# A change to a kernel

A Trainium2 kernel in raw Bass. Each change is traced through the code before it is run; then its result is given, and at the end why.

## The inputs

From the reference program:

~~~python
D_MODEL = 1024
BATCH = 1
SEQ = 512
DEPTH = 1
GRID_W = 64
CTX_LEN = 256
EPS = 1e-6
NA_HEADS = 8
HEAD_DIM = 64
NA_WIDTH = NA_HEADS * HEAD_DIM
NA_ROWS = 8
NA_COLS = 16
ROPE_THETA = 10000.0
SSD_HEADS = 8
SSD_HEAD_DIM = 64
SSD_WIDTH = SSD_HEADS * SSD_HEAD_DIM
SSD_GROUPS = 2
SSD_STATE = 128
SSD_CONV = 3
SSD_CHUNK = 128
GN = SSD_GROUPS * SSD_STATE
XBC_WIDTH = SSD_WIDTH + 2 * GN
MIX_WIDTH = NA_WIDTH + SSD_WIDTH
IN_WIDTH = 3 * NA_WIDTH + SSD_WIDTH + XBC_WIDTH + 2 * SSD_HEADS
D_FF = 2816
FFN_CONV = 3
N_MIXERS = 2
ATT_Q_HEADS = 16
ATT_KV_HEADS = 4
ATT_GROUP = ATT_Q_HEADS // ATT_KV_HEADS
ATT_HEAD_DIM = 64
WINDOW = 128
ATT_BLOCK = 128
REL_BUCKETS = 32
REL_MAX_DIST = 128
RET_HEADS = 4
RET_QK_DIM = D_MODEL // RET_HEADS
RET_V_DIM = 2 * RET_QK_DIM
RET_CHUNK = 128
ROPE_BASE = 10000.0
FFN_HIDDEN = -(-8 * D_MODEL // (3 * 256)) * 256
_drawn_inputs = setup_inputs
def setup_inputs(seed=0):
    out = dict(first_inputs(seed))
    for name, value in second_inputs(seed + 1).items():
        if name != "x":
            out[name + "_2"] = value
    return out
def setup_inputs(seed=0):
    import zlib
    import numpy as np
    out = dict(_drawn_inputs(seed))
    spreads = {}
    factors = {'ctx': 17.372,
     'rpb': 7.085,
     'ssd_conv_b': 8.0,
     'ssd_d': 8.0,
     'ffn_conv_b': 8.0,
     'att_sink_2': 8.0,
     'mix_norm_pre_2': 4.493,
     'mix_norm_post_2': 3.291,
     'ffn_norm_pre_2': 3.019,
     'ffn_norm_post_2': 4.415,
     'c_ctx': 5.075}
    for name, (base, spread) in spreads.items():
        noise = np.random.default_rng([zlib.crc32(name.encode()), seed]).standard_normal(out[name].shape)
        drawn = base * np.exp(spread * noise) if base else spread * noise
        out[name] = __import__('jax').numpy.asarray(drawn.astype(out[name].dtype))
    for name, factor in factors.items():
        out[name] = (out[name] * factor).astype(out[name].dtype)
    return out
~~~

## The kernel

This version passes the check below. Parts that the changes do not touch are left out, as marked.

~~~python
from contextlib import ExitStack
import concourse.bass as bass
import numpy as np
from concourse import mybir
ALU = mybir.AluOpType
ACT = mybir.ActivationFunctionType
F32 = mybir.dt.float32
F32R = mybir.dt.float32r
AX_X = mybir.AxisListType.X
P = 128
D = 1024
DC = D // P
S = 512
CTX = 256
ROWS = 8
# ... lines 16 to 21 left out
QH = 16
BUCKETS, MAX_DIST, WINDOW = 32, 128, 128
NEG = -1e30
BLK = 2048
B_IN, B_OUT, B_UP, B_DOWN = 0, 12, 16, 38
B_QKV, B_O, B_UP2, B_DOWN2, B_END = 49, 55, 59, 81, 92
# ... lines 28 to 72 left out
def build(nc, T):
    es = ExitStack()
    with es:
# ... lines 76 to 79 left out
        ps = [es.enter_context(nc.psum_tensor(f"bank{i}", [P, 512], F32)) for i in range(8)]
        w_raw = [sb(f"w_raw{s}", [P, BLK]) for s in range(2)]
        w_hi = [sb(f"w_hi{s}", [P, BLK], F32R) for s in range(2)]
        w_lo = [sb(f"w_lo{s}", [P, BLK], F32R) for s in range(2)]
        h_hi = sb("h_hi", [P, DC, S], F32R)
        h_lo = sb("h_lo", [P, DC, S], F32R)
        ada = sb("ada_ring", [P, 2 * BLK])
# ... lines 87 to 98 left out
        def view(tensor, at, *dims):
            v = tensor[:, at:at + int(np.prod(dims))]
            if len(dims) == 2:
                return v.rearrange("p (a b) -> p a b", b=dims[1])
            if len(dims) == 3:
                return v.rearrange("p (a b c) -> p a b c", b=dims[1], c=dims[2])
            return v
        def view4(tensor, at, a, b, c):
            return tensor[:, at:at + a * b * c].rearrange("p (a b c) -> p a b c", b=b, c=c)
        def A(at, *dims):
            return view(arena, at, *dims)
        def par_(name, rows=P):
            return par[0:rows, PCOL[name][0]:PCOL[name][0] + PCOL[name][1]]
        def con_(name):
            return con[:, CCOL[name][0]:CCOL[name][0] + CCOL[name][1]]
        ident, trif, trib, ones = con_("ident"), con_("trif"), con_("trib"), con_("ones")
# ... lines 115 to 122 left out
        neg_max, row_sum, row_inv, sink_e = (view(small, 192 + 16 * k, 16) for k in range(4))
        neg_a = small[:, 368:384]
        neg_sink, sink_in, ctx_top = view(small, 256, 16), view(small, 272, 16), view(small, 288, 16)
# ... lines 126 to 134 left out
        hi_done, lo_done = sem("hi_done"), sem("lo_done")
        half_used = sem("half_used")
        tile_free = sem("tile_free")
# ... lines 138 to 160 left out
        at2 = {n: sem(f"att2_{n}") for n in ("scores", "nmax", "probs", "sinkin", "sinke", "rinv", "norm",
                                              "ptr", "pt_act", "pt_dve", "pv", "ohi", "olo")}
        sd = {n: sem(f"ssd_{n}") for n in ("tr", "tok", "cs", "col", "wend", "xw", "st", "stf", "cb", "cbf", "bc",
                                           "dmin", "dexp", "e", "bcf", "m", "y", "yf", "yz", "sq", "mean", "root", "yn", "hi", "lo")}
        brow_dram = nc.dram_tensor("bias_rows", (16, 512), F32, kind="Internal").ap()
        copies_dram = nc.dram_tensor("bias_copies", (16, P, 512), F32, kind="Internal").ap()
        block = es.enter_context(nc.Block())
        row_slot = [ada[:, 0:BLK], ada[:, BLK:], A(A_ACC1, BLK), A(A_ACC1 + BLK, BLK)]
        X, XR, HC = A(A_X, DC, S), A(A_XR, DC, S), A(A_HCTX, DC, CTX)
# ... lines 170 to 191 left out
        def load_ada(eng, src, c, off=0):
# ... lines 193 to 195 left out
        def load_block(sp, b, off=0, wait_pe=False):
            if b >= 2 or not isinstance(off, int):
                sp.wait_ge(lo_done, (b - 1) + off)
                if wait_pe:
                    sp.wait_ge(half_used, 2 * (b - 1))
            src = T["w"][bass.ds(b + off, 1)].rearrange("a p n -> p (a n)")
            sp.dma_start(w_raw[b % 2][:], src).then_inc(raw_in[b % 2], 16)
        def high(act, b, off=0, used=None):
            act.wait_ge(raw_in[b % 2], 16 * (b // 2 + 1) + off * 8)
            if b >= 2:
                act.wait_ge(half_used, 2 * (b - 1 if used is None else used) + 2 * off)
            nc.scalar.activation(w_hi[b % 2][:], w_raw[b % 2][:], ACT.Copy).then_inc(hi_done, 1)
        def low(pool, b, off=0, used=None):
            pool.wait_ge(hi_done, b + 1 + off)
            if b >= 2:
                pool.wait_ge(half_used, 2 * (b - 1 if used is None else used) + 2 * off)
            for q in range(4):
                part = slice(q * 512, q * 512 + 512)
                last = nc.gpsimd.tensor_tensor(w_lo[b % 2][:, part], w_raw[b % 2][:, part], w_hi[b % 2][:, part], ALU.subtract)
            last.then_inc(lo_done, 1)
        def chunk_products(b, ft, bank, k, first=0, final=DC - 1):
            hi, lo = (w[b % 2][:, :].rearrange("p (f k n) -> p f k n", f=2, k=DC) for w in (w_hi, w_lo))
            for m, (w, x) in enumerate(((hi, h_hi), (hi, h_lo), (lo, h_hi))):
                last = nc.tensor.matmul(bank[:, :], w[:, ft, k, :], x[:, k, :], start=k == first and m == 0, stop=k == final and m == 2)
            return last
        def products(pe, b, ft, bank, off=0):
# ... lines 222 to 246 left out
        def down_products(pe, b, off, gslot, bank_free=None):
# ... lines 248 to 291 left out
        def squares(act, r, c, src, buf, n=S, scale=1.0):
# ... lines 293 to 308 left out
        def mean(pe, r, buf, bank, n=S):
# ... lines 310 to 325 left out
        def sqrt_table():
            nc.scalar.activation(warm, con_("eps"), ACT.Sqrt)
        def root(act, r, bank, n=S, eps="eps"):
# ... lines 329 to 333 left out
        def spread(pe, r, bank, n=S, of=None):
# ... lines 335 to 352 left out
        def normalise(dve, m, src, xn, hb, bank, aside=None):
# ... lines 354 to 371 left out
        y_part, y_inverse, y_mean = small[:, 336:344], small[:, 344:348], small[:, 348:352]
        x_part, x_inverse, x_mean = small[:, 352:360], small[:, 360:364], small[:, 364:368]
        wdt_ready, hctx_scaled, xr_done, v2_done, v2_free, mod2_ready, wdt_h = map(sem, (
            "wdt_ready", "hctx_scaled", "xr_done", "v2_done", "v2_free", "mod2_ready", "wdt_h"))
        F_OUT, F_UP, F_QKV, F_UP2 = 24, 32, 76, 88
# ... lines 377 to 389 left out
        for c in range(0, 6, 2):
            src = [(bT, k * 128) if k < 4 else (bcT, (k - 4) * 128) for k in (c, c + 1)]
# ... lines 392 to 396 left out
        NG = 16
        TURN1 = (4, 5, 6, 3)
        prob1, pt1 = [A(at, 512) for at in A_PROB], [A(at, 4, 256) for at in A_PT]
        def attention1_pe(pe, turns):
            s = at1
            def scores(G, odd):
                j, t, u = G // 4, G % 4, 2 * G + odd
                if u >= 3:
                    pe.wait_ge(s["probs"], u - 2)
                q = q1[:, j, odd, t * 128:(t + 1) * 128]
                nc.tensor.matmul(ps[u % 3][:, 0:256], q, tokens(kT[:, j, :], KEY_COL[t], 32), start=True, stop=True)
                nc.tensor.matmul(ps[u % 3][:, 256:512], q, kcT[:, j, :], start=True, stop=True).then_inc(s["scores"], 1)
            def turn(G, odd):
# ... lines 410 to 415 left out
                for kb in range(4):
                    part = slice(kb * 128, (kb + 1) * 128)
# ... lines 418 to 439 left out
        def out1(G, odd):
            j, t = G // 4, G % 4
            rows, at = slice(64 * odd, 64 * odd + 64), 128 * odd
            hi, lo = (h[rows, j:j + 1, :].rearrange("p a (r t c) -> p (a t) r c", r=ROWS, t=4)[:, t] for h in (h_hi, h_lo))
            return hi, lo, ps[7][rows, at:at + 128].rearrange("p (r c) -> p r c", r=ROWS)
        def attention1_act(act, turns):
            s = at1
            def exp(G, odd):
                u = 2 * G + odd
                act.wait_ge(s["nmax"], u + 1)
                if u >= 4:
                    act.wait_ge(s["ptr"], u - 3)
                nc.scalar.activation(prob1[u % 4], ps[u % 3][:, :], ACT.Exp, scale=-1.0, bias=neg_max[:, u % 16:u % 16 + 1],
                                     accum_out=row_sum[:, u % 16:u % 16 + 1]).then_inc(s["probs"], 1)
# ... lines 454 to 462 left out
            def out_high(G):
                act.wait_ge(s["pv"], G + 1)
                for odd in range(2):
                    hi, lo, src = out1(G, odd)
# ... lines 467 to 477 left out
        def attention1_dve(dve, turns):
            s = at1
            def top(G, odd):
                j, t, u = G // 4, G % 4, 2 * G + odd
                local = ps[u % 3][:, 0:256].rearrange("p (r c) -> p r c", r=ROWS)
                at, col = VAR_AT[VARIANT[t]], slice(u % 16, u % 16 + 1)
                dve.wait_ge(s["scores"], u + 1)
                nc.vector.tensor_tensor(local, local, mask[:, VARIANT[t]], ALU.add).then_inc(s["top"], 1)
                nc.vector.tensor_reduce(ctx_top[:, col], ps[u % 3][:, 256:512], AX_X, ALU.min).then_inc(s["top"], 1)
                dve.wait_ge(s["top"], 2 * u + 2)
                nc.vector.tensor_tensor_reduce(out=local, in0=local, in1=bias_w[:, :, 2 * j + odd, at:at + 32], scale=-1.0,
                                               scalar=ctx_top[:, col], op0=ALU.add, op1=ALU.min,
                                               accum_out=neg_max[:, col]).then_inc(s["nmax"], 1)
# ... lines 491 to 494 left out
            def out_low(G):
                for odd in range(2):
                    dve.wait_ge(s["ohi"], 2 * G + odd + 1)
                    hi, lo, src = out1(G, odd)
                    nc.vector.tensor_tensor(lo, src, hi, ALU.subtract).then_inc(s["olo"], 1)
            for G in turns:
# ... lines 501 to 507 left out
                if G in (5, 7, 9, 11):
                    q = (G - 5) // 2
                    if q == 0:
                        dve.wait_ge(hi_done, B_OUT + 2)
                    part = slice(q * 512, q * 512 + 512)
                    last = nc.vector.tensor_tensor(w_lo[1][:, part], w_raw[1][:, part], w_hi[1][:, part], ALU.subtract)
                    if q == 3:
                        last.then_inc(lo_done, 1)
        def attention1_pool(pool):
            s = at1
            for u in range(2 * NG):
                pool.wait_ge(s["rinv"], u // 2 + 1)
                nc.gpsimd.tensor_scalar(prob1[u % 4], prob1[u % 4], row_inv[:, u % 16:u % 16 + 1], 1.0,
                                        ALU.mult, ALU.mult).then_inc(s["norm"], 1)
        NG = 16
# ... lines 523 to 536 stand in the diff
                u = 4 * G + hq
# ... lines 538 to 566 stand in the diff
                if G >= 2:
                    weigh(G - 2)
                if 1 <= G <= NG:
                    turn(G - 1, 0)
                    turn(G - 1, 1)
                if G < NG:
                    scores(G, 2)
                if 1 <= G <= NG:
                    turn(G - 1, 2)
# ... lines 576 to 582 stand in the diff
                u = 4 * G + hq
                act.wait_ge(s["nmax"], u + 1)
# ... lines 585 to 591 stand in the diff
                u = 4 * G + hq
                act.wait_ge(s["ptr"], u + 1)
# ... lines 594 to 610 stand in the diff
                    out_high(G - 2)
# ... lines 612 to 618 stand in the diff
                if G < NG:
# ... lines 620 to 628 stand in the diff
                dve.wait_ge(s["scores"], u + 1)
# ... lines 630 to 636 stand in the diff
                four, g = slice(4 * (G % 4), 4 * (G % 4) + 4), G // 4
                dve.wait_ge(s["nmax"], 4 * G + 4)
                nc.vector.tensor_tensor(sink_in[:, four], neg_max[:, four], par_("sink")[:, 4 * g:4 * g + 4], ALU.add)\
                    .then_inc(s["sinkin"], 1)
            def inverse(G):
                four = slice(4 * (G % 4), 4 * (G % 4) + 4)
                dve.wait_ge(s["sinke"], G + 1)
# ... lines 644 to 672 stand in the diff
                if G < NG:
                    top(G, 3)
                    sink_input(G)
        def attention2_pool(pool):
            s = at2
            for G in range(NG):
                g, t, lo, hi = span2(G)
                pool.wait_ge(s["rinv"], G + 1)
                for hq in range(4):
# ... lines 682 to 687 stand in the diff
        x_dt = [A(A_XDT + 512 * u, 512) for u in range(4)]
        c_exp = [A(A_CS + 1024 * u, 8, 128) for u in range(4)]
# ... lines 690 to 702 left out
        def ssd_pool():
            pool = nc.gpsimd
            pool.wait_ge(at1["pv"], NG)
# ... lines 706 to 727 left out
        def ssd_pe(pe):
            pe.wait_ge(at1["olo"], 2 * NG)
# ... lines 730 to 738 left out
            def sums(c):
                if c:
                    pe.wait_ge(sd["cb"], 2 * c)
                for g in range(2):
                    last = nc.tensor.matmul(ps[0][:, g * 128:(g + 1) * 128], chunk_of(bT, c)[:, g], chunk_of(cT, c)[:, g],
                                            start=True, stop=True)
                last.then_inc(sd["cb"], 1)
                for d in range(2):
                    n = 2 * c + d
                    if n >= 2:
                        pe.wait_ge(sd["dmin"], n - 1)
                    for h in range(HEADS):
                        col = dtok[:, c, 16 + 8 * d + h:17 + 8 * d + h]
                        last = nc.tensor.matmul(ps[1 + 2 * d + h // 4][:, (h % 4) * 128:(h % 4 + 1) * 128],
                                                col.to_broadcast([P, P]), tri[d], start=True, stop=True)
                    last.then_inc(sd["bc"], 1)
            def outputs(c):
                pe.wait_ge(sd["m"], 2 * c + 2)
                pe.wait_ge(sd["cbf"], 2 * c + 2)
                if c >= 2:
                    pe.wait_ge(sd["yf"], c - 1)
                for h in range(HEADS):
                    hp, hh = h // 2, h % 2
                    out = ps[5 + c % 2][64 * hh:64 * hh + 64, hp * 128:(hp + 1) * 128]
                    cols = slice(h * 64, h * 64 + 64)
                    for d in range(2):
                        u = 2 * (c % 2) + d
                        nc.tensor.matmul(out, hin[:, 4 * d + c, cols], c_exp[u][:, h, :], start=d == 0, stop=False)
                        last = nc.tensor.matmul(out, x_dt[u][:, cols], decay[u][:, h, :], start=False, stop=d == 1)
                last.then_inc(sd["y"], 1)
            def y_mean(c):
                pe.wait_ge(sd["sq"], c + 1)
                for f in range(4):
                    last = nc.tensor.matmul(ps[7][:, c:c + 1], y_sq[:, f, :], con_("mean512")[:, 0:1], start=f == 0, stop=f == 3)
# ... lines 773 to 786 stand in the diff
                last = nc.tensor.matmul(ps[7][:, t * P:(t + 1) * P], y_root[:, t:t + 1].to_broadcast([P, P]), ident, start=True, stop=True)
            last.then_inc(sd["root"], 1)
        def ssd_act(act):
            for n in range(9):
                if n < 8:
# ... lines 792 to 795 left out
                    for half in range(2):
                        last = nc.scalar.activation(ex[d][:, 4 * half:4 * half + 4, :].rearrange("p a b -> p (a b)"),
                                                    ps[1 + 2 * d + half][:, :], ACT.Exp)
                    last.then_inc(sd["e"], 1)
                if n:
                    act.wait_ge(sd["dmin"], n)
# ... lines 802 to 807 stand in the diff
            nc.scalar.activation(y_root, ps[7][:, 0:4], ACT.Sqrt, bias=con_("eps")).then_inc(sd["root"], 1)
            for hp in range(4):
                act.wait_ge(sd["yn"], hp + 1)
                nc.scalar.activation(h_hi[:, 4 + hp, :], xsT[:, hp, :], ACT.Copy).then_inc(sd["hi"], 1)
# ... lines 812 to 816 left out
        def ssd_dve(dve, link):
# ... lines 818 to 831 left out
            def exponents(n):
                c, d = n // 2, n % 2
                if d == 0:
                    dve.wait_ge(sd["cb"], 2 * c + 1)
# ... lines 836 to 841 left out
                    last.then_inc(sd["cb"], 1)
# ... lines 843 to 850 left out
                nc.vector.tensor_scalar(decay[n % 4], decay[n % 4], 0.0, None, ALU.min).then_inc(sd["dmin"], 1)
            def factors(n):
                c, d = n // 2, n % 2
                dve.wait_ge(sd["dexp"], n + 1)
                cb = cbm[c % 2][:, 2 * d:2 * d + 2, :].unsqueeze(2).to_broadcast([P, 2, 4, 128])
# ... lines 856 to 887 left out
        def _(sp):
# ... lines 889 to 907 left out
            load_block(sp, 2, wait_pe=True)
            load_block(sp, 3, wait_pe=True)
            sp.wait_ge(brow_sb, 1)
            sp.dma_start(brow_dram, brow).then_inc(brow_out, 16)
            for b in range(4, 11):
                load_block(sp, b, wait_pe=b - 2 < 7)
            sp.wait_ge(ada_used, 24)
            for r in range(ROWS):
                sp.dma_start(ada[16 * r:16 * r + 16, 0:3072], T["rpb"][:, (7 - r) * NA_HEADS * WT:(15 - r) * NA_HEADS * WT]).then_inc(bias_in, 16)
            sp.dma_start(ada[:, 3072:3840], T["mask"]).then_inc(bias_in, 16)
            src = bass.AP(tensor=brow_dram.tensor, offset=0, ap=[[512, QH], [0, P], [1, 512]])
            sp.wait_ge(brow_out, 16)
            sp.dma_start(copies_dram, src).then_inc(copies_out, 16)
# ... lines 921 to 937 left out
            load_block(sp, 50)
            sp.wait_ge(mod2_ready, 1)
            sp.wait_ge(g_split, 11)
            def load_bias2(g):
                src = bass.AP(tensor=copies_dram.tensor, offset=4 * g * 512 * P + P - 1, ap=[[511, P], [512 * P, 4], [1, 384]])
                sp.dma_start(b2[:, g % 2], src).then_inc(bias2_in[g % 2], 16)
            sp.wait_ge(copies_out, 16)
            load_bias2(0)
            load_bias2(1)
            with sp.Fori(0, 3) as i:
                for u in range(2):
                    load_block(sp, 51 + u, 2 * i)
            load_block(sp, 57)
            load_block(sp, 58)
            for g in (2, 3):
                sp.wait_ge(at2["nmax"], 16 * (g - 1))
                load_bias2(g)
            with sp.Fori(0, 16) as i:
                for u in range(2):
                    load_block(sp, 59 + u, 2 * i)
            load_block(sp, 91)
            for t in range(4):
# ... lines 960 to 965 left out
        def _(pool):
# ... lines 967 to 987 left out
            low(pool, B_DOWN + 8)
            low(pool, B_DOWN + 9)
            for f in range(3):
                plain_sum(f)
            low(pool, B_DOWN + 10)
            plain_sum(3)
            plain_sum(4)
            low(pool, B_QKV)
            plain_sum(5)
# ... lines 997 to 1003 stand in the diff
            low(pool, 59, used=56)
            low(pool, 60, used=57)
# ... lines 1006 to 1010 left out
            low(pool, 61)
# ... lines 1012 to 1016 left out
        def _(pe):
# ... lines 1018 to 1039 left out
            def ctx_product(n, off=0):
                raw = w_raw[(n // 2) % 2][:, :].rearrange("p (f k n) -> p f k n", f=2, k=DC)
                if n >= 2:
                    pe.wait_ge(ctx_free, n - 1 + off)
# ... lines 1044 to 1048 left out
            def w_in_tile(n, off=0, ctx=True):
                pe.wait_ge(tile_free, n - 3 + off)
# ... lines 1051 to 1105 left out
            pe.wait_ge(tile_free, 22)
            attention1_pe(pe, range(1))
            w_in_tile(23, ctx=False)
            pe.wait_ge(tile_free, 23)
# ... lines 1110 to 1113 left out
            def tiles(b0, f0, turns):
                with pe.Fori(0, turns) as i:
                    for n in range(4):
                        pe.wait_ge(tile_free, f0 + n - 3 + 4 * i)
                        products(pe, b0 + n // 2, n % 2, ps[n], 2 * i)
            def last_turn(b, f):
                for n in (0, 1):
                    pe.wait_ge(tile_free, f + n - 3)
                    products(pe, b, n, ps[n])
                pe.wait_ge(tile_free, f)
                pe.wait_ge(lo_done, b + 2)
                for k in range(4):
                    for ft in (0, 1):
                        last = chunk_products(b + 1, ft, ps[2 + ft], k)
                last.then_inc(low_chunks_read, 1)
                for ft in (0, 1):
# ... lines 1130 to 1139 stand in the diff
                for t in (0, 1):
                    pe.wait_ge(g_split, g0 + t + 1)
# ... lines 1142 to 1148 left out
                pe.wait_ge(lo_done, b0 + 8)
# ... lines 1150 to 1156 left out
                for f in range(2, DC):
                    b = b0 + 7 + f // 2
                    if f % 2 == 0:
                        pe.wait_ge(lo_done, b + 1)
                    for k in range(DC):
                        last = chunk_products(b, f % 2, ps[f], k, None, DC - 1)
                        if f == DC - 1 and k == 5:
                            mean_head(pe, r, SQ2, 4)
# ... lines 1165 to 1171 stand in the diff
                    last = chunk_products(B_OUT, ft, ps[ft], k)
                    if k == DC - 1:
                        last.then_inc(half_used, 1)
            for k in range(DC):
                last = nc.tensor.matmul(ps[5 + k // 4][:, k % 4 * P:(k % 4 + 1) * P], silu_c2[:, k:k + 1].to_broadcast([P, P]), ident,
                                        start=True, stop=True)
            last.then_inc(row2_done, 1)
            for ft in (0, 1):
                for k in range(4, DC):
                    last = chunk_products(B_OUT + 1, ft, ps[2 + ft], k)
# ... lines 1182 to 1186 left out
            pe.wait_ge(tile_free, F_UP)
# ... lines 1188 to 1200 left out
            def one_tile(b0, f0, n):
                pe.wait_ge(tile_free, f0 + n - 3)
                products(pe, b0 + n // 2, n % 2, ps[n % 4])
# ... lines 1204 to 1212 left out
            one_tile(B_QKV, F_QKV, 4)
            one_tile(B_QKV, F_QKV, 5)
            for f in range(4, DC):
                turn_residual(f)
            one_tile(B_QKV, F_QKV, 6)
            one_tile(B_QKV, F_QKV, 7)
            for j in range(4):
                pe.wait_ge(xrt_out, (5, 6, 8, 8)[j])
                for f in range(4):
                    at = 4 * (j % 2) + f
# ... lines 1223 to 1229 stand in the diff
                for f in range(2):
# ... lines 1231 to 1240 stand in the diff
                    w = row_weights(B_O + j)
                    for k in range(2):
# ... lines 1243 to 1246 left out
                pe.wait_ge(lo_done, B_O + 4)
                last_rows(pe, (B_O + 2, B_O + 3), (4, 6))
# ... lines 1249 to 1252 left out
            def lead_turned():
# ... lines 1254 to 1265 left out
                pe.wait_ge(lo_done, B_UP2 + 1)
# ... lines 1267 to 1274 left out
                pe.wait_ge(lo_done, B_UP2 + 2)
# ... lines 1276 to 1279 left out
            def down_rows(b0, g0, bank_free):
                pe.wait_ge(g_split, g0 + 1)
                pe.wait_ge(lo_done, b0 + 1)
                w = row_weights(b0)
                for ts in ((2, 3), (0, 1)):
                    if ts[0] == 0:
                        pe.wait_ge(tile_free, bank_free)
# ... lines 1287 to 1315 left out
        def _(act):
# ... lines 1317 to 1342 left out
            for c in range(DC):
                nc.scalar.activation(HC[:, c, :], HC[:, c, :], ACT.Identity, bias=mod1[:, c, 1:2],
                                     scale=gain1[:, c, 1:2]).then_inc(hctx_ready, 1)
            taps = 0
            for n, (kind, j) in enumerate(KINDS):
# ... lines 1348 to 1351 left out
                if kind in ("xs", "b", "c"):
# ... lines 1353 to 1356 left out
                    for dst, src, buf, made, summed in todo:
# ... lines 1358 to 1361 left out
                        nc.scalar.activation(buf, src, ACT.Identity, bias=conv[:, 3, m:m + 1],
                                             scale=conv[:, 1, m:m + 1]).then_inc(tap_done, 1)
# ... lines 1364 to 1386 left out
                if kind == "q":
# ... lines 1388 to 1390 left out
                    for q in range(4):
                        to, of = slice(32 * q, 32 * q + 32), slice(32 * (q ^ 1), 32 * (q ^ 1) + 32)
# ... lines 1393 to 1413 left out
            def gate(b0, f0, conv_taps, u, i=0):
                act.wait_ge(tile_free, f0 + 2 * u - 2 + 4 * i)
                act.wait_ge(half_used, 2 * b0 + 2 * u + 1 + 4 * i)
                buf, bank = HB2[:, u % 2, :], ps[2 * (u % 2)]
                if conv_taps:
                    j = 2 * i + u
                    nc.scalar.activation(buf, bank[:, :], ACT.Identity, bias=fconv[:, 3, bass.ds(j, 1)],
                                         scale=fconv[:, 1, bass.ds(j, 1)]).then_inc(tap_done, 1)
# ... lines 1422 to 1493 left out
            def residual_root():
                act.wait_ge(res_mean, 1)
                nc.scalar.activation(res_col, ps[4][:, 4:8], ACT.Sqrt, bias=con_("eps")).then_inc(res_root, 1)
            affine(act, 2, lambda c: gain3[:, c:c + 1], lambda c: mod2[:, c:c + 1], XN2, HB2, residual_root)
            def qk_highs(n):
                act.wait_ge(half_used, 2 * B_QKV + n + 1)
                if n < 2:
                    for k in range(4):
                        to, of = slice(64 * (k % 2), 64 * (k % 2) + 64), slice(64 * (k // 2), 64 * (k // 2) + 64)
                        last = nc.scalar.activation(k2[to, 2 * n + k // 2, 0, :], ps[n % 4][of, :], ACT.Copy)
                else:
                    for k in range(2):
                        last = nc.scalar.activation(q2[0:64, 2 * (n - 4) + k, :], ps[n % 4][64 * k:64 * k + 64, :], ACT.Copy, scale=0.125)
                last.then_inc(qk_high, 1)
# ... lines 1508 to 1518 left out
            high(act, 53)
            qk_highs(5)
            for f in range(4, DC):
                residual_rows(f)
            qk_highs(6)
            high(act, 54)
            qk_highs(7)
            for j in range(4):
                act.wait_ge(prow_ps, j + 1)
# ... lines 1528 to 1539 stand in the diff
            high(act, 60, used=57)
            def y_statistic(q, t):
                squared = junk if q < 4 else junk_end
# ... lines 1543 to 1548 left out
                nc.scalar.activation(y_inverse[:, t:t + 1], y_part[:, 2 * t + 1:2 * t + 2], ACT.Sqrt, bias=y_mean[:, t:t + 1],
                                     scale=1.0 / D).then_inc(o_root, 1)
            def x_statistic(t):
# ... lines 1552 to 1555 left out
                nc.scalar.activation(x_inverse[:, t:t + 1], x_part[:, 2 * t:2 * t + 1], ACT.Sqrt, bias=x_mean[:, t:t + 1],
                                     scale=1.0 / D).then_inc(x_root, 1)
                act.wait_ge(x_inv, t + 1)
                nc.scalar.activation(XN[:, t, 512:D], XRT[:, t, 512:D], ACT.Copy, scale=x_inverse[:, t:t + 1]).then_inc(xn_right, 1)
# ... lines 1560 to 1566 left out
            act.wait_ge(tile_free, F_UP2 + 44)
# ... lines 1568 to 1584 left out
        def _(dve):
            link = Chain(dve, dve_ch)
            def add_ada1(c):
                s = c % 2
                dve.wait_ge(ada_in[s], 16 * (c // 2 - 3))
                for f in range(2):
                    at, src = 2 * (c - 8) + f, ada[:, s * BLK + f * D:s * BLK + (f + 1) * D]
# ... lines 1592 to 1594 left out
            def add_ada2(j, off=0):
                s = j % 2
                dve.wait_ge(ada_in[s], 16 * ((24 + j) // 2 - 3) + 8 * off)
                for f in range(2):
                    src = ada[:, s * BLK + f * D:s * BLK + (f + 1) * D]
# ... lines 1600 to 1639 left out
            def rope(src, dst, scale, turned=None):
# ... lines 1641 to 1643 left out
                if turned is None:
                    for q in range(4):
                        to, of = slice(32 * q, 32 * q + 32), slice(32 * (q ^ 1), 32 * (q ^ 1) + 32)
# ... lines 1647 to 1689 left out
            for n, (kind, j) in enumerate(KINDS):
# ... lines 1691 to 1693 left out
                bank, cbank = ps[n % 4], ps[4 + n % 2][:, 0:CTX]
# ... lines 1695 to 1757 left out
            def gated(u, i=0):
                j, buf, bank = 2 * i + u, HB2[:, u % 2, :], 2 * (u % 2)
# ... lines 1760 to 1777 left out
            def down_dve(g0, with_ada):
# ... lines 1779 to 1786 left out
                if with_ada:
# ... lines 1788 to 1794 left out
                    nc.vector.tensor_tensor(post2, mod2[:, 40:48], par_("ffnpost"), ALU.mult).then_inc(mod2_ready, 1)
# ... lines 1796 to 1811 left out
            dve.wait_ge(scale_out, 5)
            for f in range(DC):
# ... lines 1814 to 1819 stand in the diff
                    dve.wait_ge(qk_high, n + 1)
                    for k in range(4):
                        to, of = slice(64 * (k % 2), 64 * (k % 2) + 64), slice(64 * (k // 2), 64 * (k // 2) + 64)
                        last = nc.vector.tensor_tensor(k2[to, 2 * n + k // 2, 1, :], bank[of, :], k2[to, 2 * n + k // 2, 0, :], ALU.subtract)
                elif n < 4:
                    last = nc.vector.tensor_copy(vt2[:, n - 2, :], bank[:, :])
                else:
                    dve.wait_ge(qk_high, n - 1)
                    for k in range(2):
# ... lines 1829 to 1840 stand in the diff
                dve.wait_ge(o_root, q + 1)
                nc.vector.reciprocal(y_inverse[:, t:t + 1], y_inverse[:, t:t + 1]).then_inc(o_inv, 1)
# ... lines 1843 to 1872 left out
            for c in range(DC):
                dve.wait_ge(aff_done, 24 + c + 1)
                nc.vector.tensor_tensor(h_lo[:, c, :], HB2[:, c % 2, :], h_hi[:, c, :], ALU.subtract).then_inc(h_low, 1)
            def gated2(u, i=0):
                dve.wait_ge(tap_silu, 36 + u + 1 + 2 * i)
                dve.wait_ge(half_used, 2 * B_UP2 + 2 * u + 2 + 4 * i)
                nc.vector.tensor_tensor(HID[:, bass.ds(2 * i + u, 1), :].rearrange("p a n -> p (a n)"), HB2[:, u % 2, :],
                                        ps[2 * (u % 2) + 1][:, :], ALU.mult).then_inc(tile_free, 2)
# ... lines 1881 to 1928 left out
def kernel(**inputs):
# ... lines 1930 to 1934 left out
    def tiles(w, order=None):
        t = w.reshape(DC, P, -1, P)
        if order is not None:
            t = t[:, :, order]
        n = t.shape[2]
        return t.reshape(DC, P, n // 2, 2, P).transpose(2, 1, 3, 0, 4).reshape(n // 2, P, BLK)
# ... lines 1941 to 1988 left out
    T = {k[:-5]: nc.dram_tensor(k, v.shape, mybir.dt.from_np(v.dtype), kind="ExternalInput").ap() for k, v in arrays.items()}
    T["out"] = nc.dram_tensor("out_dram", (P, 4, D), F32, kind="ExternalOutput").ap()
# ... lines 1991 to 1994 left out
~~~

## The check

Each version is built for the chip and then run in the instruction-level simulator with its race detector on. The run must end, and the outputs must be finite and agree with the reference within bounds. A version can fail by a data race, a semaphore race, a deadlock, NaN or inf, wrong values, a read of memory that it has not written, or a refusal by the build. The simulator fills memory that was never written with NaN and refuses most reads of bytes that still belong to an earlier tile.

## Change 1, to the kernel above

~~~diff
--- before.py
+++ after.py
@@ -523,14 +523,18 @@
         q2, k2 = view(over, A2_Q - A_OVER, QH, 512), view4(over, A2_K - A_OVER, 4, 2, 512)
         b2 = view4(arena, A2_BIAS, 2, 4, 384)
         prob2, pt2 = A(A2_PROB, 8, 384), view4(arena, A2_PT, 2, 3, 512)
-        vt2, vtok2 = view(ada, 0, 2, 512), view4(ada, 1024, 4, 4, 128)
+        vt2, vtok2 = view(ada, 0, 2, 512), view4(ada, 1024, 4, 4, 64)
+        SCORE2 = (4, 5, 6)
         def span2(G):
             g, t = G // 4, G % 4
             lo, hi = max(t - 1, 0), min(t + 1, 3) + 1
             return g, t, lo, hi
-        def heads2(bank, odd):
-            return bank[64 * odd:64 * odd + 64, :].rearrange("p (a b n) -> p a b n", a=2, b=2)[:, :, odd, :]
-        def attention2_pe(pe):
+        def place2(hq):
+            return 256 * (hq % 2) + 128 * (hq // 2)
+        def out2(G, h):
+            g, t = G // 4, G % 4
+            return h[:, 2 * g:2 * g + 2, t * 128:(t + 1) * 128]
+        def attention2_pe(pe, ahead):
             s = at2
             def scores(G, hq):
                 g, t, lo, hi = span2(G)
@@ -538,29 +542,39 @@
                 if u >= 3:
                     pe.wait_ge(s["probs"], u - 2)
                 for part in range(2):
-                    last = nc.tensor.matmul(ps[u % 3][:, 0:128 * (hi - lo)], q2[:, 4 * g + hq, t * 128:(t + 1) * 128],
+                    last = nc.tensor.matmul(ps[SCORE2[u % 3]][:, 0:128 * (hi - lo)], q2[:, 4 * g + hq, t * 128:(t + 1) * 128],
                                             k2[:, g, part, lo * 128:hi * 128], start=part == 0, stop=part == 1)
                 last.then_inc(s["scores"], 1)
             def turn(G, hq):
                 g, t, lo, hi = span2(G)
                 pe.wait_ge(s["norm"], 4 * G + hq + 1)
-                if G:
+                if G == 0:
+                    pe.wait_ge(tile_free, F_QKV + 9 + hq)
+                else:
                     pe.wait_ge(*((s["pt_act"], 3 * G - 2 + hq) if hq < 3 else (s["pt_dve"], G)))
                 for kb in range(hi - lo):
                     part = slice(kb * 128, (kb + 1) * 128)
-                    last = nc.tensor.transpose(ps[3 + hq][:, part], prob2[:, (4 * G + hq) % 8, part], ident)
+                    last = nc.tensor.transpose(ps[hq][:, part], prob2[:, (4 * G + hq) % 8, part], ident)
                 last.then_inc(s["ptr"], 1)
             def weigh(G):
                 g, t, lo, hi = span2(G)
                 pe.wait_ge(s["pt_act"], 3 * G + 3)
                 pe.wait_ge(s["pt_dve"], G + 1)
                 if G:
-                    pe.wait_ge(s["olo"], 2 * G)
-                for kb in range(hi - lo):
-                    last = nc.tensor.matmul(ps[7][:, :], vtok2[:, lo + kb, g, :], pt2[:, G % 2, kb, :],
-                                            start=kb == 0, stop=kb == hi - lo - 1)
+                    pe.wait_ge(s["olo"], G)
+                for odd in range(2):
+                    for kb in range(hi - lo):
+                        last = nc.tensor.matmul(ps[7][64 * odd:64 * odd + 64, 0:256], vtok2[:, lo + kb, g, :],
+                                                pt2[:, G % 2, kb, 256 * odd:256 * odd + 256], start=kb == 0, stop=kb == hi - lo - 1)
                 last.then_inc(s["pv"], 1)
-            for G in range(NG + 2):
+            if ahead:
+                for hq in range(3):
+                    scores(0, hq)
+                return
+            scores(0, 3)
+            for G in range(1, NG + 2):
+                if G == 4:
+                    pe.wait_ge(tile_free, F_UP2)
                 if G < NG:
                     scores(G, 0)
                     scores(G, 1)
@@ -576,7 +590,7 @@
                     turn(G - 1, 3)
                 if G < NG:
                     scores(G, 3)
-        def attention2_act(act):
+        def attention2_act(act, ahead):
             s = at2
             def exp(G, hq):
                 g, t, lo, hi = span2(G)
@@ -585,7 +599,7 @@
                 if u >= 8:
                     act.wait_ge(s["ptr"], u - 7)
                 w = 128 * (hi - lo)
-                nc.scalar.activation(prob2[:, u % 8, 0:w], ps[u % 3][:, 0:w], ACT.Exp, scale=-1.0, bias=neg_max[:, u % 16:u % 16 + 1],
+                nc.scalar.activation(prob2[:, u % 8, 0:w], ps[SCORE2[u % 3]][:, 0:w], ACT.Exp, scale=-1.0, bias=neg_max[:, u % 16:u % 16 + 1],
                                      accum_out=row_sum[:, u % 16:u % 16 + 1]).then_inc(s["probs"], 1)
             def copy(G, hq):
                 g, t, lo, hi = span2(G)
@@ -594,17 +608,20 @@
                 if G >= 2:
                     act.wait_ge(s["pv"], G - 1)
                 n = hi - lo
-                nc.scalar.activation(pt2[:, G % 2, 0:n, hq * 128:(hq + 1) * 128],
-                                     ps[3 + hq][:, 0:128 * n].rearrange("p (k q) -> p k q", k=n), ACT.Copy).then_inc(s["pt_act"], 1)
+                nc.scalar.activation(pt2[:, G % 2, 0:n, place2(hq):place2(hq) + 128],
+                                     ps[hq][:, 0:128 * n].rearrange("p (k q) -> p k q", k=n), ACT.Copy).then_inc(s["pt_act"], 1)
             def out_high(G):
-                g, t, lo, hi = span2(G)
                 act.wait_ge(s["pv"], G + 1)
-                for odd in range(2):
-                    nc.scalar.activation(h_hi[64 * odd:64 * odd + 64, 2 * g:2 * g + 2, t * 128:(t + 1) * 128],
-                                         heads2(ps[7], odd), ACT.Copy).then_inc(s["ohi"], 1)
+                nc.scalar.activation(out2(G, h_hi), ps[7][:, 0:256].rearrange("p (a n) -> p a n", a=2), ACT.Copy).then_inc(s["ohi"], 1)
+            if ahead:
+                for hq in range(3):
+                    exp(0, hq)
+                return
             for G in range(NG + 2):
                 four = slice(4 * (G % 4), 4 * (G % 4) + 4)
-                if G < NG:
+                if G == 6:
+                    high(act, B_O + 1)
+                if 1 <= G < NG:
                     exp(G, 0)
                     exp(G, 1)
                 if G >= 2:
@@ -612,7 +629,7 @@
                 if 1 <= G <= NG:
                     copy(G - 1, 0)
                     copy(G - 1, 1)
-                if G < NG:
+                if 1 <= G < NG:
                     exp(G, 2)
                 if 1 <= G <= NG:
                     copy(G - 1, 2)
@@ -620,9 +637,10 @@
                     exp(G, 3)
                     act.wait_ge(s["sinkin"], G + 1)
                     nc.scalar.activation(sink_e[:, four], sink_in[:, four], ACT.Exp).then_inc(s["sinke"], 1)
-        def attention2_dve(dve, link):
+        def attention2_dve(dve, link, ahead):
             s = at2
-            link(nc.vector.tensor_scalar(neg_sink, par_("sink"), -1.0, None, ALU.mult))
+            if ahead:
+                link(nc.vector.tensor_scalar(neg_sink, par_("sink"), -1.0, None, ALU.mult))
             def top(G, hq):
                 g, t, lo, hi = span2(G)
                 u, w, off = 4 * G + hq, 128 * (hi - lo), (1 - (t - lo)) * 128
@@ -630,7 +648,7 @@
                 if u % 16 == 0:
                     dve.wait_ge(bias2_in[g % 2], 16 * (g // 2 + 1))
                 h = 4 * g + hq
-                nc.vector.tensor_tensor_reduce(out=ps[u % 3][:, 0:w], in0=ps[u % 3][:, 0:w], in1=b2[:, g % 2, hq, off:off + w], scale=-1.0,
+                nc.vector.tensor_tensor_reduce(out=ps[SCORE2[u % 3]][:, 0:w], in0=ps[SCORE2[u % 3]][:, 0:w], in1=b2[:, g % 2, hq, off:off + w], scale=-1.0,
                                                scalar=neg_sink[:, h:h + 1], op0=ALU.add, op1=ALU.min,
                                                accum_out=neg_max[:, u % 16:u % 16 + 1]).then_inc(s["nmax"], 1)
             def sink_input(G):
@@ -644,29 +662,31 @@
                 link(nc.vector.tensor_tensor(row_sum[:, four], row_sum[:, four], sink_e[:, four], ALU.add))
                 nc.vector.reciprocal(row_inv[:, four], row_sum[:, four]).then_inc(s["rinv"], 1)
             def out_low(G):
-                g, t, lo, hi = span2(G)
-                for odd in range(2):
-                    dve.wait_ge(s["ohi"], 2 * G + odd + 1)
-                    to = (slice(64 * odd, 64 * odd + 64), slice(2 * g, 2 * g + 2), slice(t * 128, (t + 1) * 128))
-                    nc.vector.tensor_tensor(h_lo[to], heads2(ps[7], odd), h_hi[to], ALU.subtract).then_inc(s["olo"], 1)
+                dve.wait_ge(s["ohi"], G + 1)
+                nc.vector.tensor_tensor(out2(G, h_lo), ps[7][:, 0:256].rearrange("p (a n) -> p a n", a=2), out2(G, h_hi), ALU.subtract)\
+                    .then_inc(s["olo"], 1)
             def copy(G):
                 g, t, lo, hi = span2(G)
                 u, n = 4 * G + 3, hi - lo
                 dve.wait_ge(s["ptr"], u + 1)
                 if G >= 2:
                     dve.wait_ge(s["pv"], G - 1)
-                nc.vector.tensor_copy(pt2[:, G % 2, 0:n, 384:512],
-                                      ps[6][:, 0:128 * n].rearrange("p (k q) -> p k q", k=n)).then_inc(s["pt_dve"], 1)
+                nc.vector.tensor_copy(pt2[:, G % 2, 0:n, place2(3):place2(3) + 128],
+                                      ps[3][:, 0:128 * n].rearrange("p (k q) -> p k q", k=n)).then_inc(s["pt_dve"], 1)
+            if ahead:
+                for hq in range(3):
+                    top(0, hq)
+                return
             for G in range(NG + 2):
-                if G < NG:
+                if 1 <= G < NG:
                     top(G, 0)
                 if 1 <= G <= NG:
                     inverse(G - 1)
-                if G < NG:
+                if 1 <= G < NG:
                     top(G, 1)
                 if G >= 2:
                     out_low(G - 2)
-                if G < NG:
+                if 1 <= G < NG:
                     top(G, 2)
                 if 1 <= G <= NG:
                     copy(G - 1)
@@ -682,6 +702,13 @@
                     u, w = 4 * G + hq, 128 * (hi - lo)
                     nc.gpsimd.tensor_scalar(prob2[:, u % 8, 0:w], prob2[:, u % 8, 0:w], row_inv[:, u % 16:u % 16 + 1], 1.0,
                                             ALU.mult, ALU.mult).then_inc(s["norm"], 1)
+                if G in (8, 9, 10, 11):
+                    if G == 8:
+                        pool.wait_ge(hi_done, B_O + 2)
+                    part = slice((G - 8) * 512, (G - 8) * 512 + 512)
+                    last = nc.gpsimd.tensor_tensor(w_lo[0][:, part], w_raw[0][:, part], w_hi[0][:, part], ALU.subtract)
+                    if G == 11:
+                        last.then_inc(lo_done, 1)
         hin = A(A_HIN, 8, 512)
         state0, xw = A(A_STATE, 2, 512), A(A_XW, 2, 512)
         decay = [view(ada, 1024 * u, 8, 128) for u in range(4)]
@@ -773,14 +800,25 @@
                 last.then_inc(sd["mean"], 1)
             sums(0)
             pe.wait_ge(sd["stf"], 10)
-            for c in range(4):
-                if c < 3:
-                    sums(c + 1)
+            def lead_half(k):
+                for n in range(4):
+                    chunk_products(B_OUT + n // 2, n % 2, ps[n], k)
+            for c in range(3):
+                sums(c + 1)
                 outputs(c)
-                if c >= 2:
-                    y_mean(c - 2)
+            y_mean(0)
+            pe.wait_ge(lo_done, B_OUT + 2)
+            pe.wait_ge(sd["cb"], 8)
+            pe.wait_ge(sd["e"], 8)
+            pe.wait_ge(sd["dmin"], 8)
+            lead_half(0)
+            y_mean(1)
+            lead_half(1)
+            outputs(3)
             y_mean(2)
+            lead_half(2)
             y_mean(3)
+            lead_half(3)
         def y_spread(pe):
             pe.wait_ge(sd["root"], 2)
             for t in range(4):
@@ -802,6 +840,7 @@
                     nc.scalar.activation(decay[(n - 1) % 4], decay[(n - 1) % 4], ACT.Exp).then_inc(sd["dexp"], 1)
                 if n >= 6 and n % 2 == 0:
                     y_squares(act, n // 2 - 3)
+            sqrt_table()
             y_squares(act, 2)
             y_squares(act, 3)
             act.wait_ge(sd["mean"], 4)
@@ -997,7 +1036,6 @@
             plain_sum(6)
             plain_sum(7)
             lows(B_O - 5, 6)
-            low(pool, B_O + 1)
             attention2_pool(pool)
             low_aside(pool, 57)
             low_aside(pool, 58)
@@ -1130,10 +1168,6 @@
                     for k in range(4, DC):
                         last = chunk_products(b + 1, ft, ps[2 + ft], k)
                     last.then_inc(half_used, 1)
-            def lead_half(k0, k1):
-                for k in range(k0, k1):
-                    for n in range(4):
-                        chunk_products(B_OUT + n // 2, n % 2, ps[n], k)
             def rest(b0, f0, turns):
                 tiles(b0 + 2, f0 + 4, turns - 1)
             def down(b0, g0, r, bank_free):
@@ -1165,7 +1199,6 @@
                     last.then_inc(half_used, 1)
                 mean_last(pe, r, SQ2, 4)
             y_spread(pe)
-            lead_half(0, 4)
             for k in range(4, DC):
                 pe.wait_ge(sd["lo"], k - 3)
                 for ft in (0, 1):
@@ -1223,7 +1256,8 @@
                     last = nc.tensor.matmul(ps[4 + j][:, f * P:(f + 1) * P], (post1, post2)[j // 2][:, at:at + 1].to_broadcast([P, P]), ident,
                                             start=True, stop=True)
                 last.then_inc(prow_ps, 1)
-            tiles(B_QKV + 4, F_QKV + 8, 1)
+            one_tile(B_QKV, F_QKV, 8)
+            one_tile(B_QKV, F_QKV, 9)
             pe.wait_ge(tile_free, F_QKV + 4)
             pe.wait_ge(prow_out, 4)
             for t in range(4):
@@ -1231,10 +1265,12 @@
                     at = (t % 2) * 256 + f * 128
                     last = nc.tensor.transpose(ps[4 + t // 2][:, at:at + 128], vt2[:, f, t * 128:(t + 1) * 128], ident)
             last.then_inc(v2_done, 1)
+            one_tile(B_QKV, F_QKV, 10)
             pe.wait_ge(v2_free, 4)
-            pe.wait_ge(tile_free, F_UP2)
-            attention2_pe(pe)
-            pe.wait_ge(at2["olo"], 2 * NG)
+            attention2_pe(pe, True)
+            one_tile(B_QKV, F_QKV, 11)
+            attention2_pe(pe, False)
+            pe.wait_ge(at2["olo"], NG)
             def output_products():
                 for j in range(2):
                     pe.wait_ge(lo_done, B_O + j + 1)
@@ -1528,12 +1564,13 @@
                 nc.scalar.activation(prow[j // 2][:, 512 * (j % 2):512 * (j % 2) + 512], ps[4 + j][:, :], ACT.Copy).then_inc(prow_out, 1)
             qk_highs(8)
             high(act, 55)
-            for n in (9, 10, 11):
-                qk_highs(n)
-            high(act, 56)
-            attention2_act(act)
+            qk_highs(9)
+            qk_highs(10)
+            attention2_act(act, True)
+            qk_highs(11)
+            attention2_act(act, False)
             sqrt_table()
-            act.wait_ge(at2["olo"], 2 * NG)
+            act.wait_ge(at2["olo"], NG)
             high_aside(act, 57)
             high_aside(act, 58)
             high(act, 59, used=56)
@@ -1814,6 +1851,8 @@
                 nc.vector.scalar_tensor_tensor(out=XR[:, f, :], in0=XR[:, f, :], scalar=par_("final")[:, f:f + 1], in1=ps[6][:, :],
                                                op0=ALU.mult, op1=ALU.mult).then_inc(xr_done, 1)
             for n in range(12):
+                if n == 11:
+                    attention2_dve(dve, link, True)
                 dve.wait_ge(half_used, 2 * B_QKV + n + 1)
                 bank = ps[n % 4]
                 if n < 2:
@@ -1829,12 +1868,12 @@
                         last = nc.vector.scalar_tensor_tensor(out=q2[64:128, 2 * (n - 4) + k, :], in0=bank[64 * k:64 * k + 64, :], scalar=0.125,
                                                               in1=q2[0:64, 2 * (n - 4) + k, :], op0=ALU.mult, op1=ALU.subtract)
                 last.then_inc(tile_free, 1)
-            dve.wait_ge(v2_done, 1)
-            for t in range(4):
-                src = ps[4 + t // 2][:, 256 * (t % 2):256 * (t % 2) + 256].rearrange("p (g n) -> p g n", g=4)
-                nc.vector.tensor_copy(vtok2[:, t].rearrange("p g (b n) -> p g b n", b=2),
-                                      src.unsqueeze(2).to_broadcast([P, 4, 2, 64])).then_inc(v2_free, 1)
-            attention2_dve(dve, link)
+                if n == 9:
+                    dve.wait_ge(v2_done, 1)
+                    for t in range(4):
+                        nc.vector.tensor_copy(vtok2[:, t].rearrange("p g n -> p (g n)"),
+                                              ps[4 + t // 2][:, 256 * (t % 2):256 * (t % 2) + 256]).then_inc(v2_free, 1)
+            attention2_dve(dve, link, False)
             def add_row(q, t, post):
                 dve.wait_ge(o_sq, 2 * q + 1)
                 nc.vector.tensor_scalar(y_mean[:, t:t + 1], y_part[:, 2 * t:2 * t + 1], 1.0 / D, EPS, ALU.mult, ALU.add).then_inc(o_bias, 1)
~~~

### Trace

1. Hunks in diff order.
 - Views: `vtok2` shrinks to 4x4x64; new `SCORE2 = (4, 5, 6)`, `place2`, `out2`.
 - PE attention 2: scores move to banks 4-6, transposes to banks 0-3, weighing to two 64-row halves of bank 7; `olo` counts once per G; an `ahead` part issues scores (0,0..2).
 - ACT: same banks, one `ohi` per G, `high(act, B_O + 1)` at G == 6.
 - DVE: same banks, one `olo` per G, `ahead` tops.
 - Pool: at G 8..11 a quarter of `w_lo[0]` each, `lo_done` incremented at G == 11.
 - SSD PE: `lead_half(k)` interleaved with `outputs(3)` and `y_mean`, banks 0-3; the old `lead_half` goes.
 - SSD ACT: an added `sqrt_table()`.
 - Pool program: `low(pool, B_O + 1)` removed.
 - PE program: tiles 8..11 of QKV issued singly, V transposes after tile 9, `ahead` before tile 11.
 - ACT and DVE programs: matching order; V copies at n == 9.
 No hunk touches the sync engine's program.

2. Views and halves. `place2` gives 0, 256, 128, 384 for hq 0..3, so even heads fill columns 0-255 and odd heads 256-511. `weigh` takes `256 * odd` into rows 64*odd, two 128-column groups for hq//2 = 0, 1. `out2` takes chunks 2g and 2g+1 by 128 tokens over all rows, matching `ps[7][:, 0:256]` as 2 x 128. The two row halves are separate quadrants, so one group's start flag does not clear the other's bits; the Trainium skill, "PSUM", says the zero region is the bank by the quadrants written. Layout agrees.

3. Counts of `ohi` and `olo`. ACT increments `ohi` once per G, DVE waits `G + 1`, increments `olo` once, and `weigh(G)` waits `olo` G before rewriting bank 7. At G = 15 that is 15; the final waits are NG = 16. Consistent.

4. Banks 0-3 at the first transposes. Is bank hq still holding QKV tile 8+hq? `turn(0, hq)` waits `tile_free, F_QKV + 9 + hq`; DVE increments once per tile, so tile 8 freed gives F_QKV + 9 = 85, tile 11 gives 88 = F_UP2. The waits cover all four banks.

5. Banks 4-6 at the ahead scores. V transposes use banks 4 and 5; PE waits `v2_free, 4` before `attention2_pe(pe, True)`, and DVE makes those four copies at n == 9, after `v2_done`. PE issues transposes after tile 9 and a wait for `F_QKV + 4`, which needs only tiles 0..3 freed. No cycle there. `prow_out, 4` also covers banks 4-7.

6. The ahead ordering. PE: tile 10, scores (0,0..2), tile 11. DVE: n = 10, three tops at n == 11, then tile 11. ACT: `qk_highs(10)`, three exps, `qk_highs(11)`. Each waits only on something issued earlier by the others. Heads 0..3 of q2 come from tiles 4 and 5, freed well before tile 10's `tile_free` wait of F_QKV + 7. The head start runs through.

7. SSD lead. Banks 0-3 were written by `sums` and read by DVE and ACT. `cb` rises twice per c, so 8 means the last mask is made; `e` 8 and `dmin` 8 cover the exponent reads. `e` for n = 7 comes after `y_squares(0)` at n = 6, which needs `outputs(0)`, issued already. `lo_done, B_OUT + 2` = 14 is raised by DVE in attention 1 at G = 11. Products with k 0..3 use the attention chunks of `h_hi` and `h_lo`, finished since `olo`. Later products with k 4.. continue with no start, in the same banks. This part closes on the printed lines.

8. Block 56 on ACT. B_O + 1 = 56, slot 0. `high` waits `half_used` 2*55 = 110; tile 11 of QKV ends at 2*49 + 12 = 110, issued by PE before its main attention loop. So at G == 6 ACT passes and `hi_done` becomes 57.

9. Block 56 on Pool. At G == 8 Pool waits `hi_done, B_O + 2` = 57, met by step 8. The subtraction reads `w_raw[0]`, `w_hi[0]`, writes `w_lo[0]`, all SBUF. `lo_done` goes from 56 (after `lows(B_O - 5, 6)`, blocks 50..55) to 57 only after Pool's G == 11 pass. Pool reaches G == 11 only past `rinv` 12.

10. Who waits on `lo_done` 57? The sync engine: `load_block(sp, 58)` does `sp.wait_ge(lo_done, (b - 1) + off)` = 57, because slot 0 still holds raw block 56. Formerly this was met before attention 2 began, by the removed `low(pool, B_O + 1)`. Question: does anything behind that load matter to attention 2? The next lines are
 `for g in (2, 3): sp.wait_ge(at2["nmax"], 16 * (g - 1)); load_bias2(g)`.
The stream is in order, so `load_bias2(2)` is issued only after `lo_done` reaches 57.

11. The consumer: DVE `top(8, 0)` has u = 32, `u % 16 == 0`, g = 2, and waits `bias2_in[0], 16 * (2 // 2 + 1)` = 32. The early `load_bias2(0)` gives 16; only `load_bias2(2)` gives the other 16.

12. Running by hand. Groups G = 0..7 use bias 0 and 1 and proceed. In DVE's iteration G = 8, `top(8, 0)` stands first, before `inverse(7)`, so DVE stops with `rinv` at 7. Pool then waits at G = 7 for `rinv` 8. It never enters G = 8, let alone G = 11, so `lo_done` stays 56. Sync waits for 57, bias 2 is never loaded, DVE waits for ever. ACT and PE stop behind `nmax` and `norm`. Could another engine raise `lo_done`? The only other printed incrementers are `low` and DVE's attention 1 quarter for block 13; block 57's `low_aside` stands after `attention2_pool` on Pool. The cycle is closed on printed lines: sync -> Pool G 11 -> DVE G 8 -> sync.

13. The remaining places. `sqrt_table()` writes only `warm`. Operands remain SBUF for Pool, and PSUM use is by PE, ACT and DVE only.

14. Weighing: layout, banks and counts of the move hold up, and no race or unwritten read shows before G = 8. The wait cycle of steps 10-12 holds on every schedule, since each wait is on a value only a later link can supply. The forecast is a hang in attention 2 at group 8.

Verdict before the run: it deadlocks (chance of passing: 3 in 100).

### Result

The version deadlocked.

~~~text
DeadlockException: Deadlock detected!
simulate(): machine quiescent with 26 timeline(s) still parked — deadlock:
  core 0 I-250: parked on SemWait { wait: SyncWait { sync_type: semaphore, id: 117, ant_name: Some("lo_done"), wait_mode: sem_ge_imm, wait_value: Some(57), wait_reg: None }, receive_overhead_ns: 0 }
  core 0 I-4151: parked on SemWait { wait: SyncWait { sync_type: semaphore, id: 197, ant_name: Some("att2_norm"), wait_mode: sem_ge_imm, wait_value: Some(29), wait_reg: None }, receive_overhead_ns: 12 }
  core 0 I-636: parked on SemWait { wait: SyncWait { sync_type: semaphore, id: 196, ant_name: Some("att2_rinv"), wait_mode: sem_ge_imm, wait_value: Some(8), wait_reg: None }, receive_overhead_ns: 35 }
[cut]
~~~

## Trying a fix

Steps 10 to 12 found it: the message shows sync at `lo_done` 57 (`load_block(sp, 58)`), PE at `att2_norm` 29 (`turn(7, 0)`) and Pool at `att2_rinv` 8. Biases 2 and 3 must not queue behind block 58; reordering sync keeps Pool's quarters at G 8..11.

~~~diff
--- before.py
+++ after.py
@@ -988,8 +988,8 @@
                     load_block(sp, 51 + u, 2 * i)
             load_block(sp, 57)
-            load_block(sp, 58)
             for g in (2, 3):
                 sp.wait_ge(at2["nmax"], 16 * (g - 1))
                 load_bias2(g)
+            load_block(sp, 58)
             with sp.Fori(0, 16) as i:
                 for u in range(2):
~~~

Bias 2 now waits only for `nmax` 16 and bias 3 for 32, both reached by G = 7. `top(8, 0)` proceeds, Pool reaches G == 11, `lo_done` becomes 57 and block 58 loads. Block 57 needs only 56, supplied before attention 2. Its buffers and semaphore counts keep their guards. The remaining risk is a race or deadlock after G = 8 in left-out lines, such as the aside helpers; it looks small. Chance of passing: 89 in 100.

The patched version passed the check.

The run confirms that moving `load_block(sp, 58)` cures the cycle; the patched version was not run on a chip. Nothing of change 1 is given up: `lo_done` 57 already comes after `rinv` 12, hence after `nmax` 48, later than the added waits. The forecast's "supplied before attention 2" holds for Pool's loop; no printed wait holds PE's first scores for it, and 56 itself rests on the left-out `lows`.

## Why change 1 failed

The rule, from the code: no wait in an in-order stream may depend on work that needs a later instruction of that stream. In the earlier passing kernel the same order of the sync stream was safe because `low(pool, B_O + 1)` stood before `attention2_pool(pool)`, so the count owed nothing to the bias loads behind the wait. A chip would hang too (not run): the Trainium skill, "Debugging Trainium Hangs", lists an unsatisfiable set of semaphore waits as a cause.

The trace in hindsight. The forecast was right, and steps 10 to 12 decided it.

Step 10 is false in "Formerly this was met before attention 2 began": the removed call preceded only Pool's loop, and no printed wait held PE's first scores or DVE's first tops back for it (PE's `turn(0, 0)` did wait on `norm`, which Pool raises only after that call). The conclusion does not need those words.

Step 7 rests on left-out lines for `y_squares`, and step 9 on the left-out `lows`. The message agrees with the reading of step 9 as far as `lo_done` below 57. The pass of the patched version, which left banks and counts alone, fits steps 2 to 9.

To carry over. When a semaphore increment is moved later, into a loop or elsewhere, list every wait in the in-order streams that needs that increment, and check whether an instruction behind such a wait feeds, directly or through other engines, any work that must come before the increment.
